# A change to a kernel

A Trainium2 kernel in raw Bass. Each change is traced through the code before it is run; then its result is given, and at the end why.

## The inputs

From the reference program:

~~~python
D_MODEL = 1024
BATCH = 1
SEQ = 256
DEPTH = 2
CHUNK = 64
N_META = 16
N_MIXERS = 2
EPS = 1e-6
GLA_HEADS = 4
GLA_KEY = D_MODEL // 2
GLA_DK = GLA_KEY // GLA_HEADS
GLA_DV = D_MODEL // GLA_HEADS
GLA_GATE_RANK = 16
GLA_TAU = 16.0
GLA_IN = 2 * GLA_KEY + 2 * D_MODEL
ATT_HEADS = 8
ATT_HEAD_DIM = D_MODEL // ATT_HEADS
KV_LATENT = 256
IDX_HEADS = 8
IDX_DIM = 64
TOPK_MAX = 256
Q_BLOCK = 128
DSA_IN = ATT_HEADS * ATT_HEAD_DIM + KV_LATENT + IDX_HEADS * IDX_DIM + IDX_DIM + IDX_HEADS
REL_BUCKETS = 32
REL_MAX_DIST = 128
D_FF = -(-(8 * D_MODEL) // (3 * 256)) * 256
N_GLA = (DEPTH + 1) // 2
N_DSA = DEPTH // 2
PAD = Q_BLOCK - N_META
N_A_LAYERS = DEPTH // 2
N_B_LAYERS = DEPTH - N_A_LAYERS
RMS_EPS = 1e-6
GN_EPS = 1e-5
ROPE_THETA = 10000.0
MASK_VALUE = -1e30
RET_HEADS = 4
RET_QK_DIM = D_MODEL // RET_HEADS
RET_V_DIM = 2 * D_MODEL // RET_HEADS
RET_IN = 2 * RET_HEADS * RET_QK_DIM + 2 * RET_HEADS * RET_V_DIM
MLA_HEADS = 8
MLA_NOPE = 128
MLA_ROPE = 64
def setup_inputs(seed=0):
    out = dict(first_inputs(seed))
    for name, value in second_inputs(seed + 1).items():
        if name != "x":
            out[name + "_2"] = value
    return out
def setup_inputs(seed=0):
    import zlib
    import numpy as np
    out = dict(_drawn_inputs(seed))
    spreads = {}
    factors = {'dsa_g_kv': 3.716,
     'norm_mix_g_2': 4.569,
     'norm_ffn_g_2': 4.986,
     'ret_gn_g_2': 8.0,
     'mla_norm_kv_g_2': 8.0,
     'mla_kv_a_norm_g_2': 8.0,
     'mla_q_a_norm_g_2': 8.0,
     'final_g_2': 2.783}
    for name, (base, spread) in spreads.items():
        noise = np.random.default_rng([zlib.crc32(name.encode()), seed]).standard_normal(out[name].shape)
        drawn = base * np.exp(spread * noise) if base else spread * noise
        out[name] = __import__('jax').numpy.asarray(drawn.astype(out[name].dtype))
    for name, factor in factors.items():
        out[name] = (out[name] * factor).astype(out[name].dtype)
    return out
~~~

## The kernel

This version passes the check below. Parts that the changes do not touch are left out, as marked.

~~~python
from contextlib import ExitStack
import numpy as np
import concourse.bass as bass
from concourse import mybir
F32 = mybir.dt.float32
F32R = mybir.dt.float32r
ALU = mybir.AluOpType
ACT = mybir.ActivationFunctionType
AX = mybir.AxisListType.X
P = 128
T = 272
NM = 16
TQ = 256
D = 1024
# ... lines 15 to 29 left out
OUT_OF_REACH = -2.0e38
TAKEN = -3.0e38
RKEY = (0, 128, 256)
RSIZE = (128, 128, 16)
NI = (272, 192, 64)
I0 = (0, 80, 208)
DOFF = (0, 272, 464)
DW = 528
C_ID, C_COSR, C_SINR, C_COSM, C_SINM, C_SCAN, C_END = 0, 128, 400, 672, 944, 1216, 1488
ROWS = [("norm_mix", 16), ("norm_ffn", 16), ("norm_final", 8), ("gla_g_out", 8), ("gla_b_a", 4),
        ("dsa_g_kv", 2), ("norm_mix_g_2", 16), ("norm_ffn_g_2", 16), ("ret_gn_g_2", 16),
        ("mla_norm_kv_g_2", 8), ("mla_kv_a_norm_g_2", 4), ("mla_q_a_norm_g_2", 6), ("final_g_2", 8)]
class Seen:
    def __init__(self, e):
        self.e, self.top = e, {}
    def wait_ge(self, sem, v):
        if v > self.top.get(sem.name, 0):
            self.top[sem.name] = v
            self.e.wait_ge(sem, v)
class Banks:
    def __init__(self, banks, s_full, sems):
        self.banks, self.s_full, self.sems = banks, s_full, sems
        self.at, self.by, self.value, self.filled = {}, [], [], {}
        self.count, self.next = dict.fromkeys(sems, 0), dict.fromkeys(sems, 0)
    def take(self, w, key, by, steps=1):
        n = len(self.by)
        if n >= 4:
            w.wait_ge(self.sems[self.by[n - 4]], self.value[n - 4])
        self.count[by] += steps
        self.at[key] = n
        self.by.append(by)
        self.value.append(self.count[by])
        return self.banks[n % 4]
    def bank(self, key):
# ... lines 64 to 76 stand in the diff
        self.pair, self.hi, self.lo = pair, pair[:, 0], pair[:, 1]
        self.s_hi, self.s_lo, self.base = s_hi, s_lo, base
def build(nc, A, out):
    ctx = ExitStack()
    with ctx:
        def sb(name, shape, dt=F32):
            return ctx.enter_context(nc.sbuf_tensor(name, shape, dt))
        def sem(name):
            return ctx.enter_context(nc.semaphore(name))
        h = sb("h", [P, KC, T])
        xx = sb("xx", [P, 2, KC, T], F32R)
        aa = sb("aa", [P, 2, FC, T], F32R)
        xh, xl, ah, al = xx[:, 0], xx[:, 1], aa[:, 0], aa[:, 1]
        raw = [sb(f"raw{i}", [P, 2048]) for i in range(NRAW)]
        uh = [sb(f"uh{i}", [P, 1024], F32R) for i in range(NFIRST)]
        ul = [sb(f"ul{i}", [P, 1024], F32R) for i in range(NUNIT)]
        cst = sb("cst", [P, C_END])
        gains = sb("gains", [P, P])
        ones = sb("ones", [P, P])
        small = sb("small", [P, 24])
        eps6, eps5, one, spare = (small[:, i:i + 1] for i in range(4))
        gx, token = small[:, 4:20], small[:, 20:23]
        rbc = sb("rbc", [P, T])
        rst = [sb(f"rst{i}", [P, T]) for i in range(2)]
        ssq = [sb(f"ssq{i}", [P, T]) for i in range(3)]
        sqt = sb("sqt", [P, 2, T])
        tmps = sb("tmp", [P, 6, T])
        tmp = [tmps[:, i, :] for i in range(6)]
        NAR = 13760
        arena = sb("arena", [P, NAR])
        psum = [ctx.enter_context(nc.psum_tensor(f"ps{i}", [P, 512], F32)) for i in range(8)]
        biasd = nc.dram_tensor("bias_rows", (8, NR * (LB + 1)), F32, kind="Internal").ap()
        ident = cst[:, C_ID:C_ID + P]
        gcol, off = {}, 0
        for name, n in ROWS:
            gcol[name] = off
            off += n
        def G(c):
            return gains[:, c:c + 1]
        class Arena:
            def __init__(self):
                self.at = 0
            def __call__(self, *shape):
                n = int(np.prod(shape))
                v = arena[:, self.at:self.at + n]
                self.at += n
                assert self.at <= NAR, self.at
                if len(shape) == 2:
                    v = v.rearrange("p (a b) -> p a b", a=shape[0])
                if len(shape) == 3:
                    v = v.rearrange("p (a b c) -> p a b c", a=shape[0], b=shape[1])
                return v
        ar = Arena()
        g_kf = ar(4, T)
        g_qf = ar(4, T)
        g_O = ar(KC, T)
        g_stage = arena[:, 0:3 * D].rearrange("p (a b) -> p a b", a=3)
        g_square = arena[:, ar.at:ar.at + D]
        g_diag = arena[:, ar.at + D:ar.at + D + 3 * P]
        g_S = [ar(5, 256) for _ in range(3)]
        grow = ar(P)
        g_et = ar(4, 5)
        g_kdt = ar(3, 512)
        g_vt = ar(3, D)
# ... lines 141 to 147 stand in the diff
        d_qi = Ef[:, 0:1024].rearrange("p (a b) -> p a b", a=4)
        d_kim = Ef[:, 1024:1024 + 2 * T].rearrange("p (a b) -> p a b", a=2)
        d_cf = Ef[:, 1568:1568 + 2 * T].rearrange("p (a b) -> p a b", a=2)
        d_E = [Ef[:, NE * j:NE * (j + 1)] for j in range(5)]
        d_KT = ar(KC, T)
        d_vt = ar(3, D)
        d_acc = ar(NE)
        d_relu = [tmps[:, 2 * j:2 * j + 2, :].rearrange("p a n -> p (a n)")[:, 0:NE] for j in range(3)]
        d_best = ar(2, 8)
        d_w8 = ar(2, 8)
        d_bias = ar(KC, NE)
        d_pt = [ar(5, P) for _ in range(2)]
        d_q = [ar(TQ) for _ in range(3)]
        d_stat = ar(4, 16)
        d_wT = d_pt[0].rearrange("p a b -> p (a b)")[:, 0:TQ]
        d_hot = d_KT[0:32, 0:2, :]
        d_brow = d_KT.rearrange("p a b -> p (a b)")[0:8, 2 * T:4 * T]
        d_rb = d_KT[0:32, 4, 0:8]
        ar = Arena()
        r_cs, r_sn = ar(T), ar(T)
        r_kq = ar(16, T)
        r_vt = ar(3, 2 * D)
        r_dk = [ar(DW) for _ in range(2)]
        r_sc = [ar(DW) for _ in range(2)]
        r_stage = r_vt[:, 0, 0:D]
        r_sqm = ar(NM)
        r_kept = [r_cs, r_sn]
        OC = [(2 * (v // 4) + v % 4) if v % 4 < 2 else (8 + 2 * (v // 4) + v % 4 - 2) for v in range(16)]
        ar = Arena()
        m_q = [ar(TQ) for _ in range(3)]
        m_qr = ar(4, TQ)
        m_KT = ar(KC, T)
        m_km = ar(2, T)
        m_vt = ar(3, D)
# ... lines 182 to 246 left out
        def qrope_slab(W, h0):
            def part(r, j):
                return r[:, j * 384:(j + 1) * 384].rearrange("p (k n) -> p k n", k=6)
            def unit(r, half):
                v = r[:, 0:1536].rearrange("p (a k n) -> p a k n", a=4, k=6)
                return v[:, :, :, 32 * half:32 * half + 32]
            slabs.append(([(lambda r, j=j: part(r, j),
                            W[:, (h0 + j) * 192 + 128:(h0 + j + 1) * 192].rearrange("(k p) n -> p k n", p=P))
                           for j in range(4)],
                          [(lambda r, half=half: unit(r, half), "heads") for half in range(2)]))
# ... lines 257 to 341 left out
        s_mm, s_ax = sem("s_mm"), sem("s_ax")
        s_dyl, s_myl, s_dout, s_mout = sem("s_dyl"), sem("s_myl"), sem("s_dout"), sem("s_mout")
        lin = Banks(psum[0:4], s_mm, {"D": sem("s_lin_dve"), "A": sem("s_lin_act"), "do": s_dout, "mo": s_mout})
        aux = Banks(psum[4:8], s_ax, {"D": sem("s_aux_dve"), "A": sem("s_aux_act"), "d": s_dyl, "m": s_myl})
# ... lines 346 to 390 left out
        def _(e):
# ... lines 392 to 418 left out
            def chunk(key, by, x, n0, n1, k0=0, part=None, pair=False):
                ps = lin.take(w, key, by)
                product(ps, x, n0, n1, k0, True, True, part, pair)
                lin.filled[key] = n_mm
            def together(keys, x, n0, n1, between=None, pair=False):
                banks = [lin.take(w, key, "D") for key in keys]
# ... lines 425 to 431 left out
            def wide(stage, x, n0, parts, side=0):
                if side:
                    together([(stage, "o", k) for k in range(side)], x, n0, T)
                for j in range(4):
                    k0 = 0
                    for p in range(parts):
                        n = unit_n(min(len(unit_end), NU - 1))
                        for c in range(2):
                            if 2 * j + c < side:
                                continue
                            key = (stage, "o", 2 * j + c)
                            ps = lin.take(w, key, "D") if p == 0 else lin.bank(key)
                            product(ps, x, n0, T, k0, p == 0, p == parts - 1, None, stage in PAIRED and j < 3)
                            lin.filled[key] = n_mm
                        k0 += n
            def rows(stage, x, ks):
                nonlocal n_mm
                u = len(unit_end)
                for j in range(KC):
                    if ks[0] == 0 and j % 2 == 0:
                        lin.take(w, (stage, "sum", j // 2), stage + "o", 2)
                    ps = lin.bank((stage, "sum", j // 2))[:, (j % 2) * TQ:(j % 2) * TQ + TQ]
                    for q, k in enumerate(ks):
                        hi, lo = unit_hi(u + q), unit_lo(u + q)
                        w.wait_ge(s_hi, u + q + 1)
                        w.wait_ge(s_lo, u + q + 1)
                        w.wait_ge(x.s_hi, k + 1)
                        w.wait_ge(x.s_lo, k + 1)
                        e.matmul(ps, hi[:, j, :], x.hi[:, k, NM:T], start=(k == 0 and j % 2 == 0), stop=False)
                        e.matmul(ps, hi[:, j, :], x.lo[:, k, NM:T], start=False, stop=False)
                        i = e.matmul(ps, lo[:, j, :], x.hi[:, k, NM:T], start=False,
                                     stop=(k == KC - 1 and j % 2 == 1))
                    if j == KC - 1 or (ks[-1] == KC - 1 and j % 2 == 1):
                        i.then_inc(s_mm, 1)
# ... lines 466 to 473 stand in the diff
                n_ax += 1
                aux.filled[key] = n_ax
            def total(key, by, s_sum, v, buf, n):
                ps = small(key, by)
                w.wait_ge(s_const, 4)
                w.wait_ge(s_sum, v)
                done(e.matmul(ps[:, 0:n], ones[:, :], buf[:, 0:n], start=True, stop=True), key)
            def to_tokens(key, src, s_src, v):
                ps = small(key, "A")
                w.wait_ge(s_src, v)
                e.transpose(ps[0:NM, 0:P], src[:, 0:NM], ident)
                for g in (1, 2):
                    i = e.transpose(ps[:, g * P:(g + 1) * P], src[:, WIN[g]:WIN[g] + P], ident)
                done(i, key)
            def ffn(f, n0, between):
                x = norm_x(2 * f + 1)
                def squared(v):
                    total(("n", 2 * f + 1), "A", s_ssq[2 * f + 1], v, ssq[0], T - n0)
                if f in PAIRED:
                    together([(f, "g", 0), (f, "g", 1)], x, n0, T, None, True)
                    squared(KC - 1)
                else:
                    together([(f, "g", 0), (f, "g", 1)], x, n0, T, lambda: squared(13))
                for j in range(FC // 2):
                    for c in range(4):
                        key = (f, "gu"[c // 2], 2 * j + c % 2)
                        if j or c >= 2:
                            chunk(key, "D", x, n0, T, 0, None, f in PAIRED)
                        between(4 * j + c)
                wide(f, ffn_y(f), n0, 3)
            w.wait_ge(s_const, 1)
            for _ in range(10):
                e.matmul(psum[3][:, 0:P], ones[:, :], ones[:, :], start=True, stop=True)
            ps = small("gain0", "D")
            w.wait_ge(s_id, 16)
            w.wait_ge(s_row0, 16)
            done(e.transpose(ps[:, 0:16], grow[0:16, :], ident[0:16, 0:16]), "gain0")
            for b, (s_in, v) in enumerate(((s_x[0], 16), (s_meta, 16), (s_x[1], 16))):
                w.wait_ge(s_in, v)
                if b == 1:
                    w.wait_ge(s_mz, 1)
                for k in range(KC):
                    ring = lin if k < 4 else aux
                    key = ("x", k)
                    ps = ring.take(w, key, "A" if k == 1 else "D") if b == 0 else ring.bank(key)
                    n = (1, 0, 2)[b]
                    i = e.transpose(ps[:, n * P:(n + 1) * P], g_stage[:, n, k * P:(k + 1) * P], ident)
                    if b == 2 and k < 4:
                        i.then_inc(s_mm, 1)
                        n_mm += 1
                        lin.filled[key] = n_mm
                    elif b == 2:
                        done(i, key)
            x = norm_x(0)
            def gate(c):
                key = ("z", c)
                ps = small(key, "D")
                w.wait_ge(s_a2, 16)
                w.wait_ge(*lin.emptied("a1"))
                done(e.matmul(ps[:, 0:T], g_a2[:, c * P:(c + 1) * P], g_ha, start=True, stop=True), key)
            def gla_v(c):
                to_tokens(("gv", c), tmp[c % 6], *lin.emptied(("gv", c)))
            def gla_k(c):
                to_tokens(("gk", c), g_kf[:, c, :], s_gkd, 1)
            def state(c):
                w.wait_ge(*aux.emptied(("gk", c)))
# ... lines 540 to 555 stand in the diff
            def gla_total(c):
                total(("gt", c), "A", s_gsq, 3 * c + 3, ssq[1 + c % 2], T)
            chunk("a1", "D", x, 0, T)
            chunk(("gk", 0), "D", x, 0, T)
            ps = small(("n", 0), "D")
            w.wait_ge(s_diag, 3)
            done(e.matmul(ps[:, 0:T], ones[:, :], g_diag[:, P - NM:3 * P], start=True, stop=True), ("n", 0))
            chunk(("gk", 1), "D", x, 0, T)
            ps = small("gain1", "D")
            w.wait_ge(s_row, 16 * (len(ROWS) - 1))
            done(e.transpose(ps[:, 0:P], grow[:, :], ident), "gain1")
            gate(0)
            gate(1)
            chunk(("gk", 2), "D", x, 0, T)
            gate(2)
            gate(3)
            chunk(("gk", 3), "D", x, 0, T)
            for c in range(4):
# ... lines 574 to 581 stand in the diff
                    gla_k(2 * s - 2)
                    gla_k(2 * s - 1)
                if 4 <= s < 12 and s % 2 == 0:
# ... lines 585 to 590 stand in the diff
                    a = t - 8
                    ps = small(("b", a), "A")
                    w.wait_ge(s_dhot, 32)
                    done(e.matmul(ps[0:8, 0:T], d_rb, d_hot[:, a, :], start=True, stop=True), ("b", a))
            ffn(0, 0, bias_rows)
            x = norm_x(2)
            def index_head(hd):
                c, m = hd // 2, hd % 2
                w.wait_ge(*lin.emptied(("di", c)))
                w.wait_ge(*lin.emptied("dki"))
                ps = small(("dI", hd), "A")
                for b in range(2):
                    i = e.matmul(ps[:, KEYS[b]], d_qi[:, c, b * P:(b + 1) * P], d_kim[:, m, 0:NKEY[b]], start=True,
                                 stop=True)
                done(i, ("dI", hd))
            def dsa_v(c):
                to_tokens(("dv", c), tmp[c % 6], *lin.emptied(("dv", c)))
            def dsa_logits(hd):
                w.wait_ge(*lin.emptied(("dq", hd)))
                ps = small(("dL", hd), "D")
                for b in range(2):
                    i = e.matmul(ps[:, KEYS[b]], d_q[hd % 3][:, b * P:(b + 1) * P], d_KT[:, hd, 0:NKEY[b]], start=True,
                                 stop=True)
                done(i, ("dL", hd))
            def weights_turned(stage, hd, E, s_p):
                Eb = [E[:, KEYS[b]] for b in range(2)]
                for b in range(2):
                    key = (stage + "P", hd, b)
                    ps = small(key, "AD"[b])
                    w.wait_ge(s_p, 2 * hd + b + 1)
                    for g in range(b + 2):
                        i = e.transpose(ps[:, g * P:(g + 1) * P], Eb[b][:, WIN[g]:WIN[g] + P], ident)
                    done(i, key)
            def attended(stage, hd, vt, pt):
                key = (stage + "V", hd)
                ps = small(key, stage)
# ... lines 627 to 633 left out
                done(i, key)
            together(["dki", ("dc", 0)], x, 0, T, lambda: total(("n", 2), "A", s_ssq[2], 13, ssq[0], T))
            chunk(("dc", 1), "D", x, 0, T)
            ps = small("dw8", "D")
# ... lines 638 to 640 left out
            done(i, "dw8")
# ... lines 642 to 672 left out
            def new_meta(t):
                if t >= 8 and t % 2 == 0 and t < 24:
                    k = (t - 8) // 2
                    ps = small(("meta", k), "A")
                    w.wait_ge(s_rstage, 16)
                    done(e.transpose(ps[:, 0:NM], r_stage[0:NM, k * P:(k + 1) * P], ident[0:NM, 0:NM]), ("meta", k))
            ffn(1, NM, new_meta)
            x = norm_x(4)
            def ret_v(c):
                ps = small(("rv", c), "A")
# ... lines 683 to 685 left out
                done(i, ("rv", c))
            def scores(hd, part):
                ps = small(("rS", hd, part), "D")
# ... lines 689 to 694 left out
                done(i, ("rS", hd, part))
            def ret_out(hd, v):
                c = 4 * hd + v
                ps = small(("rO", c), "A")
# ... lines 699 to 703 left out
                done(i, ("rO", c))
# ... lines 705 to 720 left out
            def both_totals():
                ps = small("both", "D")
                w.wait_ge(s_const, 4)
                w.wait_ge(s_both, 8)
                done(e.matmul(ps[:, 0:T], ones[:, :], ssq[1][:, :], start=True, stop=True), "both")
# ... lines 726 to 748 left out
            def mla_logits(hd):
# ... lines 750 to 754 left out
                ps = small(("mL", hd), "A")
# ... lines 756 to 760 left out
                done(i, ("mL", hd))
# ... lines 762 to 796 left out
            def turn(k):
                for b in range(2):
                    n = 2 * (k // 4) + b
                    key = ("res", n)
                    if n not in outs:
                        outs[n] = small(key, "AD"[n // 2])
                    w.wait_ge(s_hg, k + 1)
                    i = e.transpose(outs[n][:, (k % 4) * P:(k % 4) * P + P], e_hg[:, k, b * P:(b + 1) * P], ident)
                    if k % 4 == 3:
                        done(i, key)
# ... lines 807 to 814 left out
            for j in range(4):
                for p in range(3):
                    for c in range(2):
                        key = (3, "o", 2 * j + c)
                        ps = lin.take(w, key, "D") if p == 0 else lin.bank(key)
# ... lines 820 to 825 left out
            ps = lin.take(w, "fac", "A")
# ... lines 827 to 833 left out
        def _(e):
            w = Seen(e)
            u = 0
            def hi():
# ... lines 838 to 844 left out
                if u in PADS:
                    w.wait_ge(s_pad, 2 * PADS.index(u) + 2)
# ... lines 847 to 857 left out
            def table(function):
                e.activation(spare[:, 0:1], one[:, :], function)
            def wide(stage, parts, i, n0, g):
                table(ACT.Sqrt)
# ... lines 862 to 868 left out
            def rows_h(s_done, i, g):
                hi()
                table(ACT.Sqrt)
# ... lines 872 to 893 left out
            def ffn(f, n0, between):
                n = T - n0
                def silu(c):
                    if f in PAIRED:
                        w.wait_ge(s_gsum, FC * PAIRED.index(f) + c + 1)
# ... lines 899 to 902 left out
                    e.activation(tmp[(2 * c + 1) % 6][:, 0:n], tmp[2 * c % 6][:, 0:n], ACT.Silu).then_inc(s_silu, 1)
# ... lines 904 to 906 left out
                for j in range(FC // 2):
                    for t in range(4):
                        hi()
                        if j == 0 and t == 2:
                            root(("n", 2 * f + 1), float(D), eps6, rbc[:, n0:T])
                            table(ACT.Silu)
# ... lines 913 to 926 left out
            table(ACT.Sqrt)
# ... lines 928 to 959 left out
            table(ACT.Exp)
            hi()
            def gla_v(c):
                to_tokens(("gv", c), g_vt[:, :, c * P:(c + 1) * P], s_gv0, 1)
            def gla_k(c):
                to_tokens(("gk", c), g_kdt[:, :, c * P:(c + 1) * P], s_gv0, 1)
            def gla_read(c):
                for v in range(2):
                    key = ("gO", c, v)
                    w.wait_ge(*aux.full(key))
                    e.activation(g_O[:, 2 * c + v, :], aux.bank(key)[:, 0:T], ACT.Copy).then_inc(aux.empties(key, "A"), 1)
            def gla_y_hi(k):
                w.wait_ge(s_gmul, k + 1)
                e.activation(ah[:, k, :], g_O[:, k, :], ACT.Copy).then_inc(s_gyh, 1)
            hi()
            hi()
            hi()
            hi()
            hi()
            for c in range(4):
                hi()
                if c == 0:
                    w.wait_ge(*aux.emptied(("z", 3)))
                    e.activation(g_zb, g_za, ACT.Abs).then_inc(s_gact, 1)
                    w.wait_ge(s_gact, 1)
                    e.activation(g_zb, g_zb, ACT.Exp, scale=-1.0).then_inc(s_gact, 1)
                    w.wait_ge(s_gact, 2)
                    e.activation(g_zb, g_zb, ACT.Ln, bias=one[:, :]).then_inc(s_gact, 1)
                if c == 3:
                    w.wait_ge(s_gdve, 10)
                    e.activation(g_za, g_za, ACT.Exp, scale=-1.0 / 16).then_inc(s_gact, 1)
                    e.activation(g_et[:, :, 0:1], g_zb[:, :, NM - 1:NM], ACT.Exp, scale=1.0 / 16).then_inc(s_gact, 1)
                    e.activation(g_et[:, :, 1:5], g_zb[:, :, 79:T:64], ACT.Exp, scale=1.0 / 16).then_inc(s_gact, 1)
            def gla_silu(c):
                w.wait_ge(*lin.emptied(("gr", c)))
                if c >= 6:
                    w.wait_ge(s_gmul, c - 5)
# ... lines 997 to 1007 stand in the diff
                    gla_k(2 * s - 4)
# ... lines 1009 to 1018 stand in the diff
                if s == 13:
                    gla_y_hi(2)
                    gla_y_hi(3)
# ... lines 1022 to 1027 stand in the diff
            def bias_rows(t):
                if t == 5:
                    w.wait_ge(s_gyl, 8)
                    e.dma_start(d_hot, A["c_hot"].rearrange("b (a n) -> b a n", a=2)).then_inc(s_dhot, 16)
                    e.dma_start(d_rb, A["rel_bias"]).then_inc(s_dhot, 16)
                if t in (9, 10):
                    a = t - 9
                    key = ("b", a)
                    w.wait_ge(*aux.full(key))
                    e.activation(d_brow[:, a * T:a * T + T], aux.bank(key)[0:8, 0:T], ACT.Copy).then_inc(
                        aux.empties(key, "A"), 1)
                if t == 11:
                    w.wait_ge(*aux.emptied(("b", 1)))
                    e.dma_start(biasd.rearrange("h (r n) -> h r n", r=NR)[:, :, 0:LB],
                                d_brow.unsqueeze(1).broadcast_to([8, NR, LB])).then_inc(s_bd, 16)
            ffn(0, 0, bias_rows)
            wide(0, 3, 2, 0, lambda k: G(gcol["norm_mix"] + 8 + k))
            def index_head(hd):
                key = ("dI", hd)
                w.wait_ge(*aux.full(key))
                if hd >= 3:
                    w.wait_ge(s_acc, 2 * hd - 4)
                e.activation(d_relu[hd % 3], aux.bank(key)[:, 0:NE], ACT.Relu, scale=0.125).then_inc(
                    aux.empties(key, "A"), 1)
            def weights_turned(stage, hd, pt):
                key = (stage + "P", hd, 0)
                w.wait_ge(*aux.full(key))
                if hd >= 2:
                    w.wait_ge(*aux.full((stage + "V", hd - 2)))
                e.activation(pt[:, 0:2, :], aux.bank(key)[:, 0:2 * P].rearrange("p (a n) -> p a n", n=P), ACT.Copy).then_inc(
                    aux.empties(key, "A"), 1)
            def y_hi(stage, hd, signal):
                key = (stage + "V", hd)
                w.wait_ge(*aux.full(key))
                e.activation(ah[:, hd, NM:T], aux.bank(key)[:, 0:TQ], ACT.Copy).then_inc(signal, 1)
# ... lines 1063 to 1068 left out
            for c in range(4):
# ... lines 1070 to 1073 left out
                if c == 2:
                    root("dct", 256.0, eps6, rst[0][:, :])
                    table(ACT.Exp)
# ... lines 1077 to 1189 left out
            for c in range(16):
# ... lines 1191 to 1199 left out
                e.activation(r_kept[c % 2], tmp[1 + c % 3][:, :], ACT.Silu).then_inc(s_rsilu, 1)
# ... lines 1201 to 1224 left out
            for hd in range(8):
                hi()
                if hd == 4:
                    root("mqt", 768.0, eps6, rst[1][:, 0:TQ])
                    table(ACT.Exp)
# ... lines 1230 to 1275 left out
            table(ACT.Sqrt)
# ... lines 1277 to 1295 left out
        def _(e):
# ... lines 1297 to 1326 left out
                e.tensor_tensor(dst, lin.bank(key)[:, 0:T - n0], rbc[:, n0:T], ALU.mult).then_inc(lin.empties(key, "D"), 1)
# ... lines 1328 to 1331 left out
            def add_h(stage, k, n0):
                key = (stage, "o", k)
                w.wait_ge(*lin.full(key))
                if stage in PAIRED:
                    ps, t, at = lin.bank(key), tmp[4 + k % 2][:, 0:TQ], 14 * PAIRED.index(stage) + 2 * k
                    if k < 6:
                        e.tensor_reduce(t, ps.rearrange("p (a n) -> p n a", a=2), AX, ALU.add).then_inc(s_half, 1)
# ... lines 1339 to 1341 left out
                    else:
                        e.tensor_tensor(t, ps[:, 0:TQ], rbc[:, NM:T], ALU.mult).then_inc(s_half, 1)
                        w.wait_ge(s_half, 14 * PAIRED.index(stage) + k + 7)
                    e.tensor_tensor(h[:, k, NM:T], h[:, k, NM:T], t, ALU.add).then_inc(lin.empties(key, "D"), 1)
                    return
                e.tensor_tensor(h[:, k, n0:T], h[:, k, n0:T], lin.bank(key)[:, 0:T - n0], ALU.add).then_inc(
# ... lines 1348 to 1352 left out
            def rows_h(stage, s_done, i, g):
                lo()
                lo()
                for j in range(KC // 2):
                    w.wait_ge(*lin.full((stage, "sum", j)))
                    for k in (2 * j, 2 * j + 1):
                        half = lin.bank((stage, "sum", j))[:, (k % 2) * TQ:(k % 2) * TQ + TQ]
                        e.tensor_tensor(h[:, k, NM:T], h[:, k, NM:T], half, ALU.add).then_inc(s_done, 1)
# ... lines 1361 to 1385 left out
            def ffn(f, n0, between):
                n = T - n0
                def sums(key, t):
                    w.wait_ge(*lin.full(key))
                    e.tensor_reduce(t, lin.bank(key).rearrange("p (a n) -> p n a", a=2), AX, ALU.add).then_inc(
# ... lines 1391 to 1429 left out
            e.memset(ones[:, :], 1.0).then_inc(s_const, 1)
            e.memset(eps6[:, :], 1e-6).then_inc(s_const, 1)
            e.memset(eps5[:, :], 1e-5).then_inc(s_const, 1)
            e.memset(one[:, :], 1.0).then_inc(s_const, 1)
            w.wait_ge(*aux.full("gain0"))
            e.tensor_copy(gains[:, 0:16], aux.bank("gain0")[:, 0:16]).then_inc(aux.empties("gain0", "D"), 1)
            def h_first(k):
                ring = lin if k < 4 else aux
                w.wait_ge(*ring.full(("x", k)))
                e.tensor_copy(h[:, k, :], ring.bank(("x", k))[:, P - NM:3 * P]).then_inc(ring.empties(("x", k), "D"), 1)
            lo()
            h_first(0)
            for k in range(KC):
                ring = lin if k < 4 else aux
                src = ring.bank(("x", k))[:, P - NM:3 * P] if k else h[:, 0, :]
                w.wait_ge(s_xh[0], k + 1)
                e.scalar_tensor_tensor(xl[:, k, :], src, G(gcol["norm_mix"] + k), xh[:, k, :].bitcast(F32), ALU.mult,
                                       ALU.subtract).then_inc(s_xl[0], 1)
            lo()
            h_first(2)
            h_first(4)
            w.wait_ge(s_tr, 1)
            e.reciprocal(token, token).then_inc(s_tr, 1)
            w.wait_ge(s_tr, 2)
            for g in range(3):
                e.tensor_scalar(g_diag[:, g * P:(g + 1) * P], ident, token[:, g:g + 1], None, ALU.mult).then_inc(s_diag, 1)
            lo()
            for k in (3, 5, 6, 7):
                h_first(k)
            def gate(c):
                key = ("z", c)
                w.wait_ge(*aux.full(key))
                e.tensor_scalar(g_za[:, c, :], aux.bank(key)[:, 0:T], G(gcol["gla_b_a"] + c), None, ALU.add).then_inc(
                    aux.empties(key, "D"), 1)
# ... lines 1464 to 1481 stand in the diff
                e.reciprocal(r, r).then_inc(s_ginv, 1)
                w.wait_ge(s_ginv, c + 1)
                for v in range(2):
                    o = g_O[:, 2 * c + v, :]
                    e.tensor_tensor(o, o, r, ALU.mult).then_inc(s_gO, 1)
            def gla_merge(k):
                o = g_O[:, k, :]
                w.wait_ge(s_gO, k + 1)
                w.wait_ge(s_gsilu, k + 1)
                e.scalar_tensor_tensor(o, o, G(gcol["gla_g_out"] + k), g_kept[k % 6], ALU.mult, ALU.mult).then_inc(s_gmul, 1)
            lo()
            w.wait_ge(*aux.full(("n", 0)))
            e.tensor_copy(rbc[:, :], aux.bank(("n", 0))[:, 0:T]).then_inc(aux.empties(("n", 0), "D"), 1)
            w.wait_ge(*aux.emptied(("n", 0)))
            scaled("a1", g_ha)
            scaled(("gk", 0), g_kf[:, 0, :])
            lo()
            lo()
            w.wait_ge(*aux.full("gain1"))
            e.tensor_copy(gains[:, 16:P], aux.bank("gain1")[:, 16:P]).then_inc(aux.empties("gain1", "D"), 1)
            w.wait_ge(*aux.emptied("gain1"))
            f0, m0 = gcol["norm_final"], gcol["norm_mix_g_2"]
            e.tensor_tensor(gx[:, 0:KC], gains[:, f0:f0 + KC], gains[:, m0:m0 + KC], ALU.mult).then_inc(s_gx, 1)
            e.tensor_tensor(gx[:, KC:2 * KC], gains[:, f0:f0 + KC], gains[:, f0:f0 + KC], ALU.mult).then_inc(s_gx, 1)
            scaled(("gk", 1), g_kf[:, 1, :])
            lo()
            gate(0)
            gate(1)
            scaled(("gk", 2), g_kf[:, 2, :])
            lo()
            gate(2)
            gate(3)
            scaled(("gk", 3), g_kf[:, 3, :])
            for c in range(4):
                lo()
                if c == 1:
                    w.wait_ge(s_gact, 3)
                    e.scalar_tensor_tensor(g_za, g_za, 0.0, g_zb, ALU.min, ALU.subtract).then_inc(s_gdve, 1)
                    w.wait_ge(s_gdve, 1)
                    w.wait_ge(s_tab, 16)
                    for q in range(4):
                        e.tensor_tensor_scan(g_zb[:, q, :], cst[:, C_SCAN:C_SCAN + T], g_za[:, q, :], 0.0, ALU.mult,
                                             ALU.add).then_inc(s_gdve, 1)
                if c == 2:
                    w.wait_ge(s_gdve, 5)
                    e.tensor_tensor(g_za[:, :, 0:NM], g_zb[:, :, 0:NM], g_zb[:, :, NM - 1:NM].broadcast_to([P, 4, NM]),
                                    ALU.subtract).then_inc(s_gdve, 1)
                    for q in range(4):
                        zc = g_zb[:, q, NM:T].rearrange("p (c n) -> p c n", n=64)
                        e.tensor_tensor(g_za[:, q, NM:T].rearrange("p (c n) -> p c n", n=64), zc,
                                        zc[:, :, 63:64].broadcast_to([P, 4, 64]), ALU.subtract).then_inc(s_gdve, 1)
                key = ("gq", c)
                w.wait_ge(*lin.full(key))
                e.scalar_tensor_tensor(g_qf[:, c, :], lin.bank(key)[:, 0:T], 128.0 ** -0.5, rbc[:, :], ALU.mult,
                                       ALU.mult).then_inc(lin.empties(key, "D"), 1)
            for s in range(16):
                if 4 <= s < 12 and s % 2 == 0:
                    state((s - 4) // 2)
                lo()
                if s == 0:
# ... lines 1542 to 1551 stand in the diff
                if s == 15:
                    gla_merge(6)
                if 6 <= s < 14:
                    w.wait_ge(*aux.full(("gv", s - 6)))
                if s >= 14:
                    w.wait_ge(s_gsilu, s - 13)
                scaled(("gv", s) if s < 8 else ("gr", s - 8), tmp[s % 6][:, :])
            gla_merge(7)
            for k in (6, 7):
                w.wait_ge(s_gyl, k)
                w.wait_ge(s_gyh, k + 1)
                e.tensor_tensor(al[:, k, :], g_O[:, k, :], ah[:, k, :].bitcast(F32), ALU.subtract).then_inc(s_gyl, 1)
            wide("g", 1, 1, 0, 0, 0, lambda k: G(gcol["norm_ffn"] + k))
            ffn(0, 0, lambda t: None)
            wide(0, 3, 2, 0, 0, 0, lambda k: G(gcol["norm_mix"] + 8 + k))
            def index_head(hd):
                nonlocal n_acc
                w.wait_ge(*aux.emptied(("dI", hd)))
                for b in range(2):
                    t, acc = d_relu[hd % 3][:, KEYS[b]], d_acc[:, KEYS[b]]
                    if hd == 0:
                        w.wait_ge(*aux.emptied("dw8"))
                        e.tensor_scalar(acc, t, d_w8[:, b, 0:1], None, ALU.mult).then_inc(s_acc, 1)
                    else:
                        w.wait_ge(s_acc, n_acc - 1)
                        e.scalar_tensor_tensor(acc, t, d_w8[:, b, hd:hd + 1], acc, ALU.mult, ALU.add).then_inc(s_acc, 1)
                    n_acc += 1
            def best_eight(k):
                for b in range(2):
                    w.wait_ge(s_best, 4 * k + 1 + b)
                    e.max(d_best[:, b, :], d_acc[:, KEYS[b]]).then_inc(s_best, 1)
                for b in range(2):
                    cur = d_acc[:, KEYS[b]]
                    w.wait_ge(s_best, 4 * k + 3 + b)
# ... lines 1586 to 1648 left out
            for t in range(14):
# ... lines 1650 to 1666 left out
                if 0 <= hd < 8:
# ... lines 1668 to 1673 left out
                    e.tensor_tensor(E, aux.bank(key)[:, 0:NE], d_bias[:, hd, :], ALU.add).then_inc(aux.empties(key, "D"), 1)
# ... lines 1675 to 1689 left out
            def meta_square(t):
                if t >= 10 and t % 2 == 0 and t < 26:
# ... lines 1692 to 1696 left out
                    else:
                        e.tensor_tensor(r_sqm, m, m, ALU.mult).then_inc(s_metasq, 1)
                        w.wait_ge(s_metasq, 2 * k)
                        e.tensor_tensor(total, total, r_sqm, ALU.add).then_inc(s_metasq, 1)
# ... lines 1701 to 1705 left out
            def both(k):
# ... lines 1707 to 1710 left out
                else:
# ... lines 1712 to 1716 left out
                    e.scalar_tensor_tensor(total, sqt[:, k % 2, 0:TQ], g, total, ALU.mult, ALU.add).then_inc(s_both, 1)
# ... lines 1718 to 1724 left out
                e.tensor_tensor(tmp[last][:, 0:n], p1, s1, ALU.mult).then_inc(lin.empties(k1, "D"), 1)
                e.tensor_tensor(tmp[last + 1][:, 0:n], p2, c1, ALU.mult).then_inc(lin.empties(k2, "D"), 1)
# ... lines 1727 to 1766 left out
            for s in range(32):
# ... lines 1768 to 1770 left out
                if s == 1:
                    w.wait_ge(*aux.full(("n", 4)))
                    e.tensor_scalar(rq, aux.bank(("n", 4))[:, 0:TQ], EPS, D * EPS * EPS, ALU.mult, ALU.add).then_inc(s_jr, 1)
                    w.wait_ge(*aux.full("both"))
                    ps = aux.bank("both")
                    e.tensor_scalar(rbc[:, 0:NM], ps[:, 0:NM], D * EPS, None, ALU.add).then_inc(s_jr, 1)
                    w.wait_ge(s_jr, 1)
                    e.tensor_tensor(rq, rq, ps[:, NM:T], ALU.add).then_inc(aux.empties("both", "D"), 1)
# ... lines 1779 to 1843 left out
            for m in range(2):
                for n, op in ((0, ALU.subtract), (2, ALU.add)):
# ... lines 1846 to 1945 left out
        def _(e):
# ... lines 1947 to 1952 left out
            def squares(i, stage, n0, between=None):
                total = ssq[0][:, 0:T - n0]
                w.wait_ge(*aux.full(("n", i - 1)))
                for k in range(KC):
# ... lines 1957 to 1970 left out
                    if k:
                        e.tensor_tensor(total, total, sq, ALU.add).then_inc(s_ssq[i], 1)
            def sum_squares(i):
                total = ssq[0][:, 0:TQ]
                for k in range(1, KC):
                    w.wait_ge(s_sq[i], k + 1)
                    w.wait_ge(s_ssq[i], k - 1)
                    e.tensor_tensor(total, total, sqt[:, k % 2, 0:TQ], ALU.add).then_inc(s_ssq[i], 1)
# ... lines 1979 to 1981 left out
            e.memset(g_vt[:, 0, :], 0.0).then_inc(s_gv0, 1)
# ... lines 1983 to 1985 left out
            for c in range(4):
# ... lines 1987 to 1994 left out
                e.tensor_tensor(total, total, sq, ALU.add).then_inc(s_gsq, 1)
# ... lines 1996 to 2008 left out
            e.tensor_tensor(total, total, sqt[:, 0, :], ALU.add).then_inc(s_dcs, 1)
            w.wait_ge(s_bias, 16 * 2 * (P // NR))
            w.wait_ge(s_mask, 1)
            def hide(hd):
                e.tensor_tensor(d_bias[:, hd, :], d_bias[:, hd, :], d_acc, ALU.add).then_inc(s_bm, 1)
# ... lines 2014 to 2028 left out
            def ret_rope(hd, a):
# ... lines 2030 to 2033 left out
                e.tensor_tensor(r_kq[:, 2 * c + 1, :], tmp[2][:, :], tmp[3][:, :], ALU.add).then_inc(s_rrope, 1)
            def ret_sum(hd):
# ... lines 2036 to 2039 left out
                e.tensor_tensor(total, o[0], o[1], ALU.add).then_inc(s_rsum, 1)
                for v in (2, 3):
                    w.wait_ge(*aux.emptied(("rO", 4 * hd + v)))
                    w.wait_ge(s_rsum, 3 * hd + v - 1)
                    e.tensor_tensor(total, total, o[v], ALU.add).then_inc(s_rsum, 1)
            def ret_squares(hd):
# ... lines 2046 to 2048 left out
                for v in range(4):
# ... lines 2050 to 2052 left out
                    if v:
                        w.wait_ge(s_rsq, 7 * hd + 2 * v)
                        e.tensor_tensor(total, total, sq, ALU.add).then_inc(s_rsq, 1)
# ... lines 2056 to 2077 left out
            def low_rank_squares(total, src, key, first, s_sum, n):
                for k, c in enumerate(first):
# ... lines 2080 to 2082 left out
                    if k:
                        w.wait_ge(s_sum, 2 * k)
                        e.tensor_tensor(total, total, sq, ALU.add).then_inc(s_sum, 1)
# ... lines 2086 to 2088 left out
            def q_rope(a):
                w.wait_ge(*lin.emptied(("mr", a, 1)))
                for g in range(4):
# ... lines 2092 to 2094 left out
                    e.tensor_tensor(m_qr[to, 2 * a + g // 2, :], tmp[2 + 2 * a][rows_, 0:TQ], tmp[3 + 2 * a][rows_, 0:TQ],
                                    ALU.add).then_inc(s_qs, 1)
# ... lines 2097 to 2110 left out
        def _(e):
# ... lines 2112 to 2132 left out
            for b in range(2):
                for half in range(2):
                    n = 2 * half + b
                    w.wait_ge(*aux.emptied(("res", n)))
                    e.dma_start(out[0, b * P:(b + 1) * P, half * 512:(half + 1) * 512], e_res[:, n, :]).then_inc(s_out, 16)
# ... lines 2138 to 2192 left out
~~~

## The check

Each version is built for the chip and then run in the instruction-level simulator with its race detector on. The run must end, and the outputs must be finite and agree with the reference within bounds. A version can fail by a data race, a semaphore race, a deadlock, NaN or inf, wrong values, a read of memory that it has not written, or a refusal by the build. The simulator fills memory that was never written with NaN and refuses most reads of bytes that still belong to an earlier tile.

## Change 1, to the kernel above

~~~diff
--- before.py
+++ after.py
@@ -64,13 +64,13 @@
         return self.banks[self.at[key] % 4]
     def full(self, key):
         return self.s_full, self.filled[key]
-    def emptied(self, key):
+    def emptied(self, key, left=0):
         n = self.at[key]
-        return self.sems[self.by[n]], self.value[n]
-    def empties(self, key, by):
+        return self.sems[self.by[n]], self.value[n] - left
+    def empties(self, key, by, left=0):
         n = self.at[key]
         self.next[by] += 1
-        assert self.by[n] == by and self.value[n] == self.next[by], key
+        assert self.by[n] == by and self.value[n] == self.next[by] + left, key
         return self.sems[by]
 class Split:
     def __init__(self, pair, s_hi, s_lo, base=0):
@@ -141,7 +141,7 @@
         g_a2, g_ha = g_kdt[:, 0, :], g_kdt[:, 1, 0:T]
         g_kept = [g_kf[:, c, :] for c in range(4)] + [ar(T) for _ in range(2)]
         g_za, g_zb = g_O[:, 0:4, :], g_O[:, 4:8, :]
-        SEG = ((0, 0, NM), (1, 0, 64), (1, 64, 128), (2, 0, 64), (2, 64, 128))
+        SEG = ((0, 0, 64), (1, 0, 64), (1, 64, 128), (2, 0, 64), (2, 64, 128))
         ar = Arena()
         NE = sum(NKEY)
         Ef = ar(2176)
@@ -466,8 +466,8 @@
                         n_mm += 1
                         lin.filled[(stage, "sum", j // 2)] = n_mm
                 unit_end.extend([n_mm] * len(ks))
-            def small(key, by):
-                return aux.take(w, key, by)
+            def small(key, by, steps=1):
+                return aux.take(w, key, by, steps)
             def done(i, key):
                 nonlocal n_ax
                 i.then_inc(s_ax, 1)
@@ -540,16 +540,20 @@
                 w.wait_ge(*aux.emptied(("gv", 2 * c + 1)))
                 for g in range(5):
                     q, a, b = SEG[g]
-                    ps = small(("gS", c, g), "D")
-                    done(e.matmul(ps[:, 0:256], g_kdt[a:b, q, c * P:(c + 1) * P], g_vt[a:b, q, 256 * c:256 * c + 256],
-                                  start=True, stop=True), ("gS", c, g))
+                    key, half = ("gS", c, max(g, 1)), 256 * (g == 1)
+                    if g != 1:
+                        ps = small(key, "D", 2 if g == 0 else 1)
+                    i = e.matmul(ps[:, half:half + 256], g_kdt[a:b, q, c * P:(c + 1) * P],
+                                 g_vt[a:b, q, 256 * c:256 * c + 256], start=True, stop=True)
+                    if g:
+                        done(i, key)
             def read_state(c):
                 w.wait_ge(*lin.emptied(("gq", c)))
                 for v in range(2):
                     ps = small(("gO", c, v), "A")
                     for g in range(5):
                         n0, n1 = (0, NM) if g == 0 else (NM + 64 * (g - 1), NM + 64 * g)
-                        w.wait_ge(*aux.emptied(("gS", c, g)))
+                        w.wait_ge(*aux.emptied(("gS", c, max(g, 1)), int(g == 0)))
                         i = e.matmul(ps[:, n0:n1], g_S[c % 3][:, g, v * P:(v + 1) * P], g_qf[:, c, n0:n1],
                                      start=True, stop=True)
                     done(i, ("gO", c, v))
@@ -574,8 +578,8 @@
                 chunk(("gq", c), "D", x, 0, T)
             for s in range(16):
                 chunk(("gv", s) if s < 8 else ("gr", s - 8), "D", x, 0, T)
-                if 6 <= s < 14 and s % 2 == 0:
-                    gla_total((s - 6) // 2)
+                if s in (6, 8):
+                    gla_total(s // 2 - 3)
                 if 1 <= s < 9:
                     gla_v(s - 1)
                 if s in (1, 2):
@@ -585,6 +589,8 @@
                     read_state((s - 4) // 2)
                 if 3 <= s < 11 and s % 2 == 1:
                     state((s - 3) // 2)
+                if s in (9, 11):
+                    gla_total((s - 5) // 2)
             wide("g", y_gla, 0, 1, 3)
             def bias_rows(t):
                 if t in (8, 9):
@@ -997,11 +1003,13 @@
                 e.activation(g_kept[c % 6], tmp[(8 + c) % 6][:, :], ACT.Silu).then_inc(s_gsilu, 1)
             for s in range(16):
                 hi()
-                if 7 <= s < 15 and s % 2 == 1:
-                    c = (s - 7) // 2
+                if s in (7, 9, 10, 12):
+                    c = (7, 9, 10, 12).index(s)
                     if c >= 2:
                         w.wait_ge(s_gO, 2 * c - 2)
                     root(("gt", c), 256.0, eps6, rst[c % 2][:, :])
+                    if c >= 2:
+                        table(ACT.Silu)
                 if 2 <= s < 10:
                     gla_v(s - 2)
                 if s in (2, 3):
@@ -1009,10 +1017,6 @@
                     gla_k(2 * s - 3)
                 if 5 <= s < 13 and s % 2 == 1:
                     gla_read((s - 5) // 2)
-                if s == 9:
-                    gla_silu(0)
-                if s >= 9:
-                    gla_silu(s - 8)
                 if s == 11:
                     gla_y_hi(0)
                     gla_y_hi(1)
@@ -1022,6 +1026,10 @@
                 if s == 15:
                     gla_y_hi(4)
                     gla_y_hi(5)
+                if s == 9:
+                    gla_silu(0)
+                if s >= 9:
+                    gla_silu(s - 8)
             gla_y_hi(6)
             gla_y_hi(7)
             wide("g", 1, 1, 0, lambda k: G(gcol["norm_ffn"] + k))
@@ -1464,18 +1472,18 @@
             def state(c):
                 S = g_S[c % 3]
                 for g in range(5):
-                    key = ("gS", c, g)
+                    key, left, half = ("gS", c, max(g, 1)), int(g == 0), 256 * (g == 1)
                     w.wait_ge(*aux.full(key))
-                    ps = aux.bank(key)
+                    ps = aux.bank(key)[:, half:half + 256]
                     if g == 0:
                         if c == 3:
                             w.wait_ge(*aux.full(("gO", 0, 1)))
-                        e.tensor_copy(S[:, 0, :], ps[:, 0:256]).then_inc(aux.empties(key, "D"), 1)
+                        e.tensor_copy(S[:, 0, :], ps).then_inc(aux.empties(key, "D", left), 1)
                     else:
                         w.wait_ge(s_gact, 6)
-                        w.wait_ge(*aux.emptied(("gS", c, g - 1)))
-                        e.scalar_tensor_tensor(S[:, g, :], S[:, g - 1, :], g_et[:, c, g:g + 1], ps[:, 0:256], ALU.mult,
-                                               ALU.add).then_inc(aux.empties(key, "D"), 1)
+                        w.wait_ge(*aux.emptied(("gS", c, max(g - 1, 1)), int(g == 1)))
+                        e.scalar_tensor_tensor(S[:, g, :], S[:, g - 1, :], g_et[:, c, g:g + 1], ps, ALU.mult,
+                                               ALU.add).then_inc(aux.empties(key, "D", left), 1)
             def gla_normed(c):
                 w.wait_ge(*aux.emptied(("gt", c)))
                 r = rst[c % 2][:, :]
@@ -1542,10 +1550,8 @@
                     w.wait_ge(s_gact, 4)
                     w.wait_ge(*lin.emptied(("gk", 3)))
                     e.tensor_tensor(g_kf, g_kf, g_za, ALU.mult).then_inc(s_gkd, 1)
-                if s in (9, 11, 13):
-                    gla_normed((s - 9) // 2)
-                if s == 14:
-                    gla_normed(3)
+                if s in (7, 9, 11, 13):
+                    gla_normed((s - 7) // 2)
                 if 10 <= s < 15 and s % 2 == 0:
                     gla_merge(s - 10)
                     gla_merge(s - 9)
~~~

### Trace

1. The hunks in order.
- `Banks.emptied` and `empties` gain `left`, an offset on the semaphore value.
- `SEG[0]` goes from rows 0:16 to rows 0:64 of block 0 of `g_kdt` and `g_vt`.
- `small` gains `steps`.
- PE `state` puts segments 0 and 1 in one aux bank, columns 0:256 and 256:512, under `("gS",c,1)`. `read_state` waits accordingly.
- PE `gla_total` moves from s=6,8,10,12 to s=6,8,9,11.
- ACT roots move from s=7,9,11,13 to 7,9,10,12, with two extra `table(ACT.Silu)` calls. The silus move to the end of the body.
- DVE `state` follows the shared bank, and `gla_normed` moves from s=9,11,13,14 to 7,9,11,13.

2. Counting on the shared bank. With D count v before the take, `small(key, "D", 2)` records v+2. DVE g=0 makes `next` v+1 with `left`=1, and v+2 == v+1+1. DVE g=1 gives v+2 == v+2+0. Segments 2 to 4 take one step each, v+3 to v+5. A later take of the bank waits for v+2, after both reads. The assertion holds for every c.

3. Can DVE read half 0 while PE writes half 1? `if g: done(i, key)` signals only after the second matmul. DVE g=0 waits `aux.full(key)`, which is that signal. PE reaches the bank again only after v+2. No bank is shared in time.

4. Does the second `start=True` harm half 0? The Trainium skill's PSUM page says it clears bits over the bank and leaves data alone. Neither half is accumulated further, so both products stand. Each half is 1 KiB, 2 KiB in all, one bank.

5. Are the two matmuls on different row tiles of one bank, which that page warns raises a collision? Segment 0 now spans rows 0:64, and segment 1 is `(1, 0, 64)`, also rows 0:64. The row tile is the same, and MATMULs complete in program order. The shared start at row 0 closes this.

6. What do rows 16:64 of block 0 hold? In `g_vt`, Pool's `e.memset(g_vt[:, 0, :], 0.0)` covers all partitions. ACT's token copies take `s_gv0, 1`, and PE waits `aux.emptied(("gv", 2 * c + 1))`, so the memset is ordered before the PE read. In `g_kdt`, block 0 is `g_a2`, all 512 columns, and `gate` already multiplies `g_a2[:, c*P:(c+1)*P]` over all 128 rows. Those bytes are therefore written and finite before PE passes `s_a2`. The transpose for tokens writes only `ps[0:NM, 0:P]`; the copy's body is left out. The purpose of the memset fits a copy of rows 0:16 only. Finite times 0 adds 0 to segment 0.

7. DVE chain. g=0 writes `S[:, 0]` and raises v+1. g=1 waits `emptied(("gS",c,1),1)` = v+1, so the same-engine read after write is covered. g=2 waits v+2, g=3 waits key 2. PE `read_state` waits v+1 for g=0, v+2 for g=1, then the rest. For c=3, buffer 0 is reused after `full(("gO", 0, 1))`, as needed.

8. Does ACT empty aux in the order PE takes it? PE "A" keys: gv0 gk0 gk1 gv1 gk2 gk3 gv2 gv3 gO0 gv4 gt0 gv5 gO1 gv6 gt1 gv7 gO2 gt2 gO3 gt3 (each gO being two). ACT: s=2 gv0 gk0 gk1; s=3 gv1 gk2 gk3; s=4 gv2; s=5 gv3 gO0; s=6 gv4; s=7 gt0 gv5 gO1; s=8 gv6; s=9 gt1 gv7 gO2; s=10 gt2; s=11 gO3; s=12 gt3. These are equal, so the assertion holds.

9. Ring waits, first trip. At s=3, gS(0,1) waits for gv1 (ACT s=3) and gS(0,4) for gv2 (ACT s=4). The old five-bank form waited for gv2 one segment earlier, so no stronger dependence appears.

10. Middle trip. At PE s=6 gt0 needs gS(1,1) emptied by DVE before its `lo` of s=6, and `s_gsq` 3 after ACT's read at s=5. ACT s=7 roots gt0, then DVE s=7 can run `gla_normed(0)`. At PE s=7, gv6 waits for gt0 and gS(2,4) waits for gv6, emptied at ACT s=8. Nothing at ACT s=7 needs PE past s=6.

11. Late trips. At PE s=9, gS(3,1) to gS(3,4) wait for gt1, gv7 and the two gO2 banks, all emptied in ACT s=9 before the silus. gt2 waits for gS(3,1), emptied by DVE at the start of s=10, and `s_gsq` 9, after ACT's read 2. Does DVE s=9 depend on gt2? It needs gt1's root and chunk 9 only. ACT s=9 then needs gr1 emptied for silu(1), which DVE s=9 gives. ACT s=10 can root gt2. At PE s=11, gt3 waits for gS(3,4) and `s_gsq` 12 after ACT's read at s=11; ACT roots it at s=12. No cycle.

12. Silus after `gla_y_hi`. ACT s=11 waits `s_gmul` 2 from DVE s=10, whose merges need silus 0 and 1 from ACT s=9. At s=13, `s_gmul` 4 comes from DVE s=12, needing silu 3 of ACT s=11. At s=15, `s_gmul` 6 comes from DVE s=14, needing silu 5 of ACT s=13 and `s_gO` 6 from `gla_normed(2)` at s=11. DVE s=15 needs silu 6 of ACT s=14. `gla_merge(7)` needs silu 7, last in ACT s=15, and `s_gO` 8 from s=13. All close.

13. Overwrites. Root 2 writes `rst[0]` after `s_gO` 2, root 3 writes `rst[1]` after `s_gO` 4; both counts follow the multiplies that read them. `gla_normed(0)` writes `g_O` in place after gt0 is emptied, which implies Pool's three `s_gsq` steps. `tmp[s % 6]` at s=14, 15 still waits for silus 0 and 1. Pool's guard on `ssq[1]` and `ssq[2]` is in left-out lines, and Pool's work is not altered by the diff. Extra table calls change no result.

14. Weighing. No step found a fault. The riskiest new access is the 64-row read of block 0; the full-block memset and the full-height gate read close it, subject to the left-out token copy. The shared bank is closed by the single `done` and equal row tiles. The forecast is a pass.

Verdict before the run: it passes the check (chance of passing: 88 in 100).

### Result

The version passed the check.

## Why change 1 passed

A near version failed with a data race:

~~~text
PsumBankConflict: PSUM bank conflict (core 0): PE WRITE(ps7) and the earlier PE WRITE(ps7) both use PSUM bank 7, partitions 0-31, and nothing orders them: the earlier instruction is PE instruction #377 and engine PE is only synchronized with PE instructions through #344. PSUM collision: two Tensor Engine matmuls from different row tiles (stationary operands at SBUF partitions 64 and 0, tiling mode 64x128) write the same PSUM bank quadrant (partitions 0-127 and 0-127) without ordering. The PE array runs different row tiles of one tiling mode concurrently; on trn2 this is NRT error 1004 (PSUM_COLLISION) at 4 or more fp32 columns per matmul and silently wrong sums at 1-2 columns.
[cut]
~~~

From that version to this one (the hunks that bear on the fault; 3 others are left out):

~~~diff
--- before.py
+++ after.py
@@ -541,10 +541,10 @@
                 for g in range(5):
                     q, a, b = SEG[g]
-                    key = ("gS", c, g // 2)
-                    if g % 2 == 0:
-                        ps = small(key, "D", 2 if g < 4 else 1)
-                    i = e.matmul(ps[:, 256 * (g % 2):256 * (g % 2) + 256], g_kdt[a:b, q, c * P:(c + 1) * P],
+                    key, half = ("gS", c, max(g, 1)), 256 * (g == 1)
+                    if g != 1:
+                        ps = small(key, "D", 2 if g == 0 else 1)
+                    i = e.matmul(ps[:, half:half + 256], g_kdt[a:b, q, c * P:(c + 1) * P],
                                  g_vt[a:b, q, 256 * c:256 * c + 256], start=True, stop=True)
-                    if g % 2 or g == 4:
+                    if g:
                         done(i, key)
             def read_state(c):
~~~

The riskiest edit puts two state matmuls into one PSUM bank with nothing between them. It holds because only segments 0 and 1 share: `key, half = ("gS", c, max(g, 1)), 256 * (g == 1)`. `SEG` gives them `(0, 0, 64)` and `(1, 0, 64)`, so both stationary operands start at partition 0 and use the same row tile. Segments 2, 3 and 4 each take a bank of their own, and `take` waits until its former contents are read.

The near version grouped by `g // 2` and called `small` only at even g. Segment 2, `(1, 64, 128)`, then shared a bank with segment 3, `(2, 0, 64)`, with no take or wait between. The message's stationary operands at partitions 64 and 0, tiling mode 64x128, fit that pair. It is the likely pair, since the message does not name the keys. Disjoint halves of the bank do not help.

The deciding rule is in the message and in the skill's PSUM page: different row tiles may not write one bank quadrant concurrently, and software must order them. The second `start=True` leaves the first half's data alone. One `done` after both matmuls keeps DVE out until both have finished, and `left` separates the two DVE reads in the semaphore count.

The trace in hindsight. The forecast was right. Step 5 decided it: it asked about row tiles and closed the question with `SEG` rows 0:64 for both sharers, which is exactly what the near version broke for segments 2 and 3. Steps 2, 3, 4 and 7 close the count, the shared read and the bank's flags. The ring and order counts of steps 8 to 12 recompute. Step 6 rested partly on the left-out body of the token copy and on a guess from the memset's purpose; step 13 left Pool's guards unread. The pass settles both doubts for the simulator only; the chip was not run.

To carry over. When several small matmuls are packed into one PSUM bank without a wait between them, compare the start partitions of their stationary operands, pair by pair. Disjoint columns do not protect different row tiles.
